# A change to a kernel

A Trainium2 kernel in Tile. Each change is traced through the code before it is run; then its result is given, and at the end why.

## The inputs

From the reference program:

~~~python
D_MODEL = 1024
BATCH = 1
SEQ = 2048
DEPTH = 1
D_INNER = D_MODEL
HEAD_DIM = 64
N_HEADS = D_INNER // HEAD_DIM
N_MIXERS = 2
GRID_W = 64
NA_ROWS = 8
NA_COLS = 16
NA_QBLOCK = 16
NA_KBLOCK = NA_QBLOCK + NA_COLS
DIL_PAIRS = ((128, 1), (512, 4), (2048, 16))
N_DIL_GROUPS = len(DIL_PAIRS)
RMS_EPS = 1e-6
NEG_INF = -1e30
kernel_name = "hybrid_natten_dilated_encoder"
_drawn_inputs = setup_inputs
def setup_inputs(seed: int = 0) -> dict:
    key = jax.random.key(seed)
    ks = jax.random.split(key, 10)
    f32 = jnp.float32
    n_in_a = 4 * D_INNER
    n_in_b = (3 * N_DIL_GROUPS + 1) * D_INNER
    return {
        "x": jax.random.normal(ks[0], (BATCH, SEQ, D_MODEL), f32),
        "norm_0": 1.0 + 0.02 * jax.random.normal(ks[1], (D_MODEL,), f32),
        "w_in_0": jax.random.normal(ks[2], (D_MODEL, n_in_a), f32) * D_MODEL ** -0.5,
        "rpb_0": 0.02 * jax.random.normal(ks[3], (N_HEADS, 2 * NA_ROWS - 1, 2 * NA_COLS - 1), f32),
        "w_out_0": jax.random.normal(ks[4], (D_INNER, D_MODEL), f32) * D_INNER ** -0.5,
        "norm_1": 1.0 + 0.02 * jax.random.normal(ks[5], (D_MODEL,), f32),
        "w_in_1": jax.random.normal(ks[6], (D_MODEL, n_in_b), f32) * D_MODEL ** -0.5,
        "w_out_1": jax.random.normal(ks[7], (D_INNER, D_MODEL), f32) * D_INNER ** -0.5,
        "norm_f": 1.0 + 0.02 * jax.random.normal(ks[8], (D_MODEL,), f32),
    }
def setup_inputs(seed=0):
    import zlib
    import numpy as np
    out = dict(_drawn_inputs(seed))
    spreads = {}
    factors = {'norm_0': 8.0, 'rpb_0': 24.106, 'norm_f': 8.985}
    for name, (base, spread) in spreads.items():
        noise = np.random.default_rng([zlib.crc32(name.encode()), seed]).standard_normal(out[name].shape)
        drawn = base * np.exp(spread * noise) if base else spread * noise
        out[name] = __import__('jax').numpy.asarray(drawn.astype(out[name].dtype))
    for name, factor in factors.items():
        out[name] = (out[name] * factor).astype(out[name].dtype)
    return out
~~~

## The kernel

This version passes the check below. Parts that the changes do not touch are left out, as marked.

~~~python
from contextlib import ExitStack
import numpy as np
import concourse.bass as bass
import concourse.tile as tile
from concourse import mybir
from concourse._compat import with_exitstack
from concourse.masks import make_identity
F32 = mybir.dt.float32
F32R = mybir.dt.float32r
BF16 = mybir.dt.bfloat16
I32 = mybir.dt.int32
AF = mybir.ActivationFunctionType
OP = mybir.AluOpType
PSUM = bass.MemoryType.PSUM
DRAM = bass.MemoryType.DRAM
S, D, H, HD = 2048, 1024, 16, 64
ROWS, GW, KH, KW = 32, 64, 8, 16
NK = D // 128
NU = 4 * D // 256
NP = H // 2
RPB_ROWS, RPB_W = 26, 32
EPS = 1e-6
ROOT = (0.703952253, 2.38924456)
ROOT_K = 2 * (2 * ROOT[0]) ** 2
# ... lines 25 to 30 stand in the diff
COL_TYPE = [0, 1, 1, 2]
TYPE_ROWS = [(0, 11), (-4, 11), (-4, 8)]
TYPE_COLS = [(0, 24), (-8, 24), (-8, 16)]
MASK_N = [[(u1 - u0) * (v1 - v0) for v0, v1 in TYPE_COLS] for u0, u1 in TYPE_ROWS]
MASK_ALL = sum(sum(n) for n in MASK_N[:2])
LAST_ALL = sum(MASK_N[2])
KINDS = {"q": 0, "k": 4, "v": 8, "g": 12}
def mask_table():
    out = []
    for t, (u0, u1) in enumerate(TYPE_ROWS):
        T = (0, 1, 3)[t]
        for c, (v0, v1) in enumerate(TYPE_COLS):
            C = (0, 1, 3)[c]
            half, qr, col, strip, kr, kc = np.ogrid[:2, T * 8:T * 8 + 8, :8, :(v1 - v0) // 8, T * 8 + u0:T * 8 + u1, :8]
            qc = C * 16 + half * 8 + col
# ... lines 46 to 49 left out
            out.append(np.where(ok, 0.0, NEG).astype(np.float32).reshape(128, -1))
    return np.concatenate(out, axis=1)
def strips(C):
    out = []
    for s in range(KEY_COLS[C][0] // 8, KEY_COLS[C][1] // 8):
        halves = [h for h in range(2) if abs(2 * C + h - s) <= 1]
        out.append((s, s - KEY_COLS[C][0] // 8, halves[0] * 64, len(halves) * 64))
    return out
@with_exitstack
def build(ctx, tc, x, xr, xt, wg, rpb, last, w_out, n0, nf, masks, out):
    nc = tc.nc
    ctx.enter_context(tc.manual_schedule())
    dram = ctx.enter_context(tc.tile_pool(name="dram", bufs=1, space=DRAM))
    qd = [dram.tile([128, S], F32, name=f"qd{p}") for p in range(NP)]
    kd = [dram.tile([128, S], F32, name=f"kd{p}") for p in range(NP)]
    sgd = [dram.tile([128, S], F32, name=f"sgd{p}") for p in range(NP)]
    vd = [dram.tile([4, S, 128], F32, name=f"vd{u}") for u in range(2)]
    ogd = [dram.tile([128, 4, NP, 128], F32, name=f"ogd{T}") for T in range(4)]
# ... lines 68 to 72 left out
    wp = pool("wp", 8)
    raw = pool("raw", 6)
    kp = pool("kp", 2)
    qp = pool("qp", 2)
    vp = pool("vp", 2)
    vhalf = []
    def vh(shape, dt, nm):
        if not vhalf:
            t = vp([128, 1024], dt, nm)
            vhalf.extend((t[:, :512], t[:, 512:]))
        return vhalf.pop(0)
    sp = pool("sp", 2)
    xp = pool("xp", 8)
    mkp = pool("mkp", 1)
    pt = pool("pt", 1)
    mp = pool("mp", 10)
    ep = pool("ep", 2)
    def sixths():
        t = pt([128, 3072], F32R, "sixths")
        return [t[:, i * 512:i * 512 + 512] for i in range(6)]
    lp = pool("lp", 1)
    ev = pool("ev", 8)
    rbp = pool("rbp", 3)
    tiny = ctx.enter_context(tc.tile_pool(name="tiny", bufs=6))
    banks = ctx.enter_context(tc.tile_pool(name="banks", bufs=8, space=PSUM))
    def bank(n, name):
        return banks.tile([128, n], F32, name=name, tag="bank")
    z = ev([128, 512], BF16, "z")
    nc.vector.memset(z, 0.0)
    zp = bank(512, "zp")
    for _ in range(8):
# ... lines 104 to 111 left out
    g0 = one.tile([128, NK], F32, name="g0")
    accs = [one.tile([128, 512], F32, name=f"acc{i}") for i in range(2)]
    nc.scalar.dma_start(g0, n0)
    def rsqrt(y, m, n):
        h = tiny.tile([128, 8], I32, name="h")[:, :n]
        a = tiny.tile([128, 8], F32, name="a")[:, :n]
        nc.vector.tensor_scalar(h, m.bitcast(I32), 1, None, op0=OP.arith_shift_right)
        nc.vector.tensor_scalar(y.bitcast(I32), h, -1, 0x5F3759DF, op0=OP.mult, op1=OP.add)
        for _ in range(3):
            nc.vector.tensor_tensor(a, y, y, OP.mult)
            nc.vector.scalar_tensor_tensor(a, a, -0.5, m, op0=OP.mult, op1=OP.mult)
            nc.vector.scalar_tensor_tensor(y, a, 1.5, y, op0=OP.add, op1=OP.mult)
    MK = []
    def load_masks():
        MK.append(mkp([128, MASK_ALL], BF16, "mk"))
# ... lines 127 to 130 left out
    woh, wol = {}, {}
    def load_item(it):
        kind, a, b = it
        t = raws[it] = raw([128, 512], F32, "raw")
        asked_at[it] = now()
        if kind == "x":
            nc.sync.dma_start(t, xt[a * 128:(a + 1) * 128, b * 512:(b + 1) * 512])
        elif kind == "w":
            nc.sync.dma_start(t, wg[a[0], :, 512 * b:512 * b + 512])
        else:
            nc.sync.dma_start(t, w_out[a * 128:(a + 1) * 128, b * 512:(b + 1) * 512])
# ... lines 142 to 209 left out
    units_two = [(k, j) for j in range(3) for k in "kqg"]
# ... lines 211 to 218 left out
    items, seen = [], set()
# ... lines 220 to 227 left out
    clock = [0.0]
    runs = [0]
    def now():
        return clock[0] + 26 * runs[0]
# ... lines 232 to 252 left out
        for _ in range(n):
# ... lines 254 to 264 left out
        while it in items[state["used"]:]:
# ... lines 266 to 273 left out
    def store(key, lag, f):
        n = len(later)
        while n and later[n - 1][0] > clock[0] + lag:
            n -= 1
        later.insert(n, (clock[0] + lag, key, f))
    def due(n):
        clock[0] += n
        while later and later[0][0] <= clock[0]:
            later.pop(0)[2]()
    written = set()
    def must(*keys):
        assert all(k in written for k in keys), keys
        for n in range(len(later) - 1, -1, -1):
            if later[n][1] in keys:
                for _ in range(n + 1):
                    later.pop(0)[2]()
                break
# ... lines 291 to 294 left out
    def give(kind, hp, c, t, bank_=False):
        while sum(e[1][0] in "kqg" for e in later) > 1:
# ... lines 297 to 299 left out
        to, at = (lambda o: lay(kind, o), of(kind, t)) if bank_ else (lambda o: o, t)
# ... lines 301 to 332 left out
        nc.scalar.activation(v, p, AF.Copy, scale=rth[:, t:t + 1] if t < 8 else 0.5)
# ... lines 334 to 336 left out
    order7 = (1, 6, 2, 7, 5, 4, 3)
    uses = {1: ("A11", "B11"), 2: ("A12", "B21"), 3: ("S4", "B22"), 4: ("A22", "T4"),
            5: ("S1", "T1"), 6: ("S2", "T2"), 7: ("S3", "T3")}
    quarter = {"A11": 0, "A12": 1, "A21": 2, "A22": 3}
    def seven_products(us, c0, X1, also):
        seq = [(n, P) for n in range(len(us)) for P in order7]
        last = len(us) - 1
        A, F, B, U = {}, {}, {}, {}
# ... lines 345 to 350 left out
        def form(n, P):
            src = A[n, uses[P][0]]
# ... lines 353 to 360 left out
        def product(n, P):
# ... lines 362 to 366 left out
            for k in range(4):
                c = slice(k * 128, k * 128 + 128)
                for m in range(3):
                    nc.tensor.matmul(B[n, P], t[:, int(m == 2), c], x[k][int(m == 1)],
                                     start=P in (1, 6, 5) and k == 0 and m == 0, stop=k == 3 and m == 2,
                                     skip_group_check=True)
# ... lines 373 to 377 left out
        def add(n, i, P):
# ... lines 379 to 401 left out
        def run():
            then = []
            for i, (n, P) in enumerate(seq):
                product(n, P)
                kind, j = us[n]
                now, then = then, []
# ... lines 408 to 434 left out
    def load_x(c0, f, k, to, cols=slice(0, 512)):
# ... lines 436 to 447 left out
    def load_v0(u, a, b, t=None, cols=slice(0, 512), by=nc.sync):
        key = u, a, b
        if key not in VR:
# ... lines 451 to 453 left out
    def split_v(u, a, b, ks=(0, 1), by=None, fresh=True):
# ... lines 455 to 485 left out
    def stage_one():
# ... lines 487 to 489 left out
        spot = mkp([128, 3, 512], F32, "spot")
        land = {f: [p([128, n], F32, "land")[:, :512] for _ in range(4)]
                for f, p, n in (("x22", xp, 512), ("x11", vh, 512))}
        land["x12"] = [kp([128, 960], F32, "land")[:, :512] for _ in range(2)] + [xp([128, 512], F32, "land") for _ in range(2)]
        sixth = sixths()
        land["x21"] = [spot[:, k] for k in range(3)] + [lp([128, 512], F32, "land")]
        slots = [(mp, 512)] * 8 + [(sp, 512)] * 2 + sixth[:2] + [(vh, 512)] * 4
# ... lines 497 to 499 left out
        def split(f, t, k, scale=None):
# ... lines 501 to 667 left out
        def t4():
# ... lines 669 to 673 left out
        def slot(*is_):
            return lambda: [ahead(i, -1) for i in is_]
        def t1(*ks):
            return lambda: [split("T1", land["x12"][k], k, "x11") for k in ks]
        v = lambda t: lambda: evac_v(1, t, ps[t])
        tile_v(4, some("T2", "x11", 0, 1, 2, 3))
        tile_v(5, v(4), t4, slot(-9), some("T3", "x22", 0, 1))
        tile_v(6, v(5), some("T3", "x22", 2, 3), slot(-8, -7))
        tile_v(7, v(6), lambda: diagonal(0), some("T4", "x21", 0), slot(-6))
        tile_v(0, v(7), lambda: spread_rstd(0), some("T4", "x21", 1), lambda: diagonal(1))
        tile_v(1, v(0), lambda: spread_rstd(1), t1(0, 1, 2))
        tile_v(2, v(1), t1(3), some("T4", "x21", 2, 3))
# ... lines 686 to 697 left out
    def stage_two():
        x12, x11, x21 = L2["x12"], L2["x11"], L2["x21"]
        x22 = [xp([128, 512], F32, "land") for _ in range(4)]
        sixth = sixths()
        for k in range(4):
            load_x(2, "x22", k, x22[k])
        slots = {"T2": [(mp, 512)] * 8,
                 "T3": [(sp, 512)] * 2 + sixth[:5] + [(lp, 512)],
                 "T4": [(vh, 512)] * 4 + [(mp, 512)] * 2 + [sixth[5], (qp, 512)]}
        def also(n, i):
            if n == 0:
                if i == 0:
                    load_ahead()
                    load_e(0, 0, xp)[0]()
                elif i == 1:
                    load_e(0, 0, xp)[1]()
                    load_masks()
                elif i == 2:
                    for f in load_e(order[1][0], 0, homes=accs):
# ... lines 717 to 726 left out
        ahead, run = seven_products(units_two, 2, X2, also)
# ... lines 728 to 734 left out
        def block(f, x, *ks):
            def g():
                if f not in X2:
                    X2[f] = [(xs([128, 512], F32R, "h"), xs([128, 512], F32R, "l")) for _ in range(4)]
                for k in ks:
# ... lines 740 to 748 left out
        def t123(*ks):
            def g():
                for k in ks:
                    a, b, c = x11[k], x12[k], x22[k]
                    nc.vector.tensor_tensor(c, c, b, OP.subtract)
                    nc.vector.tensor_tensor(b, b, a, OP.subtract)
                    nc.vector.tensor_tensor(a, a, c, OP.add)
            return g
        def t4(*ks):
            def g():
                for k in ks:
                    nc.vector.tensor_tensor(x21[k], x21[k], x11[k], OP.subtract)
            return g
        def form(f, x, *ks):
            def g():
                for k in ks:
                    h, l = (place_of(a) for a in slots[f][2 * k:2 * k + 2])
                    X2.setdefault(f, []).append((h, l))
                    split_to(h, l, x[k], None)
            return g
        def t1(*ks):
            def g():
                for k in ks:
                    split_to(*X2["B12"][k], x12[k], None)
                X2["T1"] = X2["B12"]
            return g
        pair(0, (8, 9), both(w(0, 3), lambda: spread_rstd(3)), both(lw(1, 0), block("B12", x12, 0, 1)), block("B12", x12, 2, 3),
             block("B22", x22, 0, 1))
        pair(0, (10, 11), both(v(0, 8, 9), block("B22", x22, 2, 3)), t123(0), t123(1), lw(1, 1))
        pair(0, (12, 13), v(0, 10, 11), t123(2), t123(3), both(t4(0, 1, 2, 3), lw(1, 2)))
        pair(0, (14, 15), both(v(0, 12, 13), w(1, 0)), both(w(1, 1), lw(1, 3)), w(1, 2), w(1, 3))
        pair(1, (12,), v(0, 14, 15), form("T2", x11, 0), form("T2", x11, 1))
        pair(1, (13,), both(v(1, 12), form("T2", x11, 2)), form("T2", x11, 3))
        pair(1, (14,), both(v(1, 13), form("T3", x22, 0)), form("T3", x22, 1))
        pair(1, (15,), both(v(1, 14), lambda: ahead(-9, -1)), form("T3", x22, 2), form("T3", x22, 3))
        pair(1, (8,), both(v(1, 15), lambda: ahead(-8, -1)), t1(0), t1(1), lambda: ahead(-7, -1))
        pair(1, (9,), both(v(1, 8), t1(2)), t1(3), lambda: ahead(-6, -1), form("T4", x21, 0))
        pair(1, (10,), both(v(1, 9), form("T4", x21, 1)), form("T4", x21, 2), form("T4", x21, 3))
        pair(1, (11,), both(v(1, 10), lambda: ahead(-5)), lambda: ahead(-4), both(lambda: ahead(-3), lambda: ahead(-2)),
             both(lambda: ahead(-1), v(1, 11)))
        for k in range(4):
            hh[k, 2], hl[k, 2] = X2["B11"][k]
            hh[k, 3], hl[k, 3] = X2["B12"][k]
            hh[4 + k, 2], hl[4 + k, 2] = X2["B21"][k]
            hh[4 + k, 3], hl[4 + k, 3] = X2["B22"][k]
        run()
    def projections():
        for n, (kind, j, ph, c) in enumerate(halves):
            state["half"] = n
            w = (KINDS[kind] + j, ph)
            for a in range(2):
                if n == len(halves) - 5 and a == 0:
                    for k in range(RES_EARLY):
                        load_res(*turns_[k])
                if n == len(halves) - 1:
                    if a == 0:
                        load_og(0)
                        load_og(1)
                    else:
                        store(("og0",), 9, lambda: split_og(0))
                consume(1)
                p = yield from group(w, a, c, n)
                state["event"] = clock[0]
# ... lines 812 to 818 stand in the diff
    lastp = {T: p for p, T in order}
    def slot(T, p):
        return 7 if p == lastp[T] else p - (p > lastp[T])
    def width(C):
        return KEY_COLS[C][1] - KEY_COLS[C][0]
    def load_k(p, T):
        r0, r1 = KEY_ROWS[T]
        n = (r1 - r0) * GW
        must(*[("k", p, c) for c in range(r0 // 8, (r1 + 7) // 8)])
        def keys():
            t = kp([128, 960], F32, "kt")
# ... lines 830 to 832 left out
    def load_q(p, T):
        must(("q", p, T))
        def queries():
            QT[p, T] = qp([128, 512], F32, "q")
            nc.sync.dma_start(QT[p, T], qd[p][:, T * 512:T * 512 + 512])
        return queries
    def load_v(p, T):
        r0, r1 = KEY_ROWS[T]
        must(*[("v", p // 4, t) for t in range(r0 // 2, (r1 + 1) // 2)])
# ... lines 842 to 844 left out
    def load_sg(p, T):
        must(("g", p, T))
        SG[p, T] = sp([128, 512], F32, "sgt")
        nc.sync.dma_start(SG[p, T], sgd[p][:, T * 512:T * 512 + 512])
    def load_e(p, ty, pool_=None, homes=None):
        r0, r1 = (4, 15) if ty == 0 else (0, 15)
        def rows(s):
            t = (homes[s] if homes else (pool_ or ep)([128, 512], F32, "e"))[:, :480]
# ... lines 853 to 855 left out
    def bias(p, ty, cty):
        m0 = sum(sum(n) for n in MASK_N[:ty]) + sum(MASK_N[ty][:cty])
# ... lines 858 to 860 left out
        for s in range(2):
            t = mp([128, 512], F32, "em")[:, :n]
            EM[p, ty, cty, s] = t
            (nc.gpsimd if attending[0] or not s else nc.vector).tensor_tensor(
                sh(t), E[p, s][:, u0 + 4:u1 + 4, v0 + 8:v1 + 8].rearrange("p u (s v) -> p s u v", v=8), sh(MK[0][:, m0:m0 + n]), OP.add)
    def load_last(p):
        if p % 2:
            ts = [mp([128, 512], F32, "em") for _ in range(6)]
        else:
            m = mkp([128, 1536], F32, "em")
            e = [ep([128, 512], F32, "em") for _ in range(2)]
            ts = [m[:, :288], m[:, 288:576], m[:, 576:960], m[:, 960:1344], e[0], e[1]]
        fs = []
        at = 0
        for cty, n in enumerate(MASK_N[2]):
            for s in range(2):
                EM[p, 2, cty, s] = t = ts.pop(0)[:, :n]
                fs.append(lambda t=t, a=at, n=n, s=s: nc.sync.dma_start(t, last[2 * p + s, :, a:a + n]))
            at += n
        return fs
    X, PT, O, ST = {}, {}, {}, {}
    def scores(i, between=None):
        p, T, cs = pairs[i]
# ... lines 884 to 886 left out
        for C in cs:
            c0, c1 = KEY_COLS[C]
            qs = slice(C * 128, C * 128 + 128)
            pst = [bank((r1 - r0) * (c1 - c0), f"s{s}") for s in range(2)]
            for s in range(2):
                a = slice(s * 64, s * 64 + 64)
                nc.tensor.matmul(pst[s], qt[a, qs], kt[a, :r1 - r0, c0:c1].rearrange("p r (s c) -> p s r c", c=8), start=True, stop=True)
            got.append((C, pst))
        ST[i] = st = tiny.tile([128, 12], F32, name="st")
        for j, (C, pst) in enumerate(got):
            n = (r1 - r0) * width(C)
            X[i, C] = [xp([128, 512], F32, f"x{s}")[:, :n] for s in range(2)]
            for s in range(2):
                o = 2 * j + s
                nc.vector.tensor_tensor_reduce(X[i, C][s], pst[s], EM[p, ROW_TYPE[T], COL_TYPE[C], s], -1.0, 1e38,
                                               OP.add, OP.min, st[:, o:o + 1])
            if between and j == 0:
                between()
            for s in range(2):
                o = 2 * j + s
                nc.scalar.activation(X[i, C][s], X[i, C][s], AF.Exp, bias=st[:, o:o + 1], scale=-1.0,
                                     accum_out=st[:, 4 + o:5 + o])
    def normalise(i, both=False, between=None):
        st = ST.pop(i)
        nc.vector.reciprocal(st[:, 8:12], st[:, 4:8])
        for j, C in enumerate(pairs[i][2]):
            if j and between:
                between()
            for s in range(2):
                o = 8 + 2 * j + s
                if both and j:
                    nc.scalar.activation(X[i, C][s], X[i, C][s], AF.Copy, scale=st[:, o:o + 1])
                else:
                    nc.gpsimd.tensor_scalar(X[i, C][s], X[i, C][s], st[:, o:o + 1], 1.0, op0=OP.mult, op1=OP.mult)
    def split(C):
        return [b for b in strips(C) if b[3] == 128], [b for b in strips(C) if b[3] == 64]
    def places(m):
        p, T = order[m]
        put, at = {}, [1024, 1024]
        for C in range(4):
            full, part = split(C)
            for b, blk in enumerate(full):
# ... lines 929 to 931 left out
            for blk in part:
                for s in range(2):
                    h = blk[2] // 64
                    put[C, blk[0], s, h] = at[h]
                    at[h] += 64
        return put
    def turns(m):
        p, T = order[m]
        k = 8 * (KEY_ROWS[T][1] - KEY_ROWS[T][0])
        put = places(m)
        PT[m] = t = pt([128, 3072], F32, "pta").rearrange("p (h c) -> p h c", h=2)
        banks_ = {}
        def copy(b):
            w = (512, 512, 384)[b]
            for h in range(2):
                (nc.vector.tensor_copy if h else lambda o, i_: nc.scalar.activation(o, i_, AF.Copy))(
                    t[:k, h, b * 512:b * 512 + w], banks_[b, h][:k, :w])
        for b in range(2):
            for h in range(2):
                banks_[b, h] = bank(512, f"ph{h}")
            if b == 0:
                banks_[2, 0], banks_[2, 1] = bank(384, "ph0"), bank(384, "ph1")
            lists = [[], []]
            for C in (2 * b, 2 * b + 1):
                full, part = split(C)
                for blks in (full, part):
                    for blk in blks:
                        for s in range(2):
                            for h in range(2):
                                if (C, blk[0], s, h) in put:
                                    lists[h].append((put[C, blk[0], s, h], C, s, blk[1] * k))
            for h in range(2):
                lists[h].sort()
            for n in range(max(len(l) for l in lists)):
                for h in range(2):
                    if n < len(lists[h]):
                        o, C, s, at = lists[h][n]
                        q = slice(64 * h, 64 * h + 64)
                        nc.tensor.transpose(banks_[o // 512, h][:k, o % 512:o % 512 + 64], X[2 * m + b, C][s][q, at:at + k], ident[q, q])
# ... lines 971 to 973 left out
    def values(i):
        p, T, cs = pairs[i]
        k = 8 * (KEY_ROWS[T][1] - KEY_ROWS[T][0])
        put = places(i // 2)
        if cs[0] == 0:
            O[p, T] = bank(512, "o")
# ... lines 980 to 982 left out
        for C in cs:
            X.pop((i, C))
            full, part = split(C)
            for b, (strip, _, q0, nq) in enumerate(full + part):
                for s in range(2):
                    h = slice(q0 // 64, (q0 + nq) // 64)
                    at = put[C, strip, s, h.start]
                    to = o[s * 64:s * 64 + 64, C * 128 + q0:C * 128 + q0 + nq]
                    nc.tensor.matmul(to.rearrange("d (h q) -> d h q", q=64) if nq > 64 else to,
                                     vt[:k, strip, s * 64:s * 64 + 64], t[:k, h, at:at + 64] if nq > 64 else t[:k, h.start, at:at + 64],
                                     start=b == 0, stop=b == len(full + part) - 1, skip_group_check=True)
        if cs[1] == 3:
            del VT[p, T]
            og = ev([128, 512], F32, "og")
            nc.vector.tensor_tensor(og, o, SG.pop((p, T)), OP.mult)
            def keep():
# ... lines 999 to 1011 stand in the diff
        for j in range(2):
            nc.sync.dma_start(accs[j], bass.AP(tensor=nf.tensor, offset=nf.offset + 512 * j,
                                               ap=[[0, 128], [1, 512]]))
            store(("nf", j), 36, lambda j=j: nc.scalar.activation(accs[j], accs[j], AF.Copy, scale=float(D) ** 0.5 * NF_SCALE))
# ... lines 1016 to 1035 stand in the diff
    def split_og(n):
        t = G[n]
# ... lines 1038 to 1058 stand in the diff
                nc.vector.tensor_tensor(y[:, s], ps[:, s], xr[:, s], OP.add)
            for k, s in enumerate(cut):
                to = st[:, (j if k == 0 else 5):(j if k == 0 else 5) + 1]
                nc.scalar.activation(xr[:, s], y[:, s], AF.Square, scale=0.5 ** 0.5, accum_out=to)
            if j == 0:
                nc.vector.tensor_scalar(st[:, 6:7], st[:, 0:1], 0.5 * D * EPS, None, op0=OP.add)
# ... lines 1065 to 1071 stand in the diff
            return
        nc.vector.tensor_tensor(y, ps, xr, OP.add)
        def square():
            nc.scalar.activation(xr, y, AF.Square, scale=0.5 ** 0.5, accum_out=st[:, j:j + 1])
            squared[0] += 1
        store(("y", n, j), 5, square)
    def finish(n):
        y, st = Y[n]
        h, r, a = st[:, 2:3], st[:, 3:4], st[:, 4:5]
        def root():
# ... lines 1082 to 1087 stand in the diff
            nc.vector.tensor_scalar(r.bitcast(I32), a.bitcast(I32), -1, 0x5EDFFFF9, op0=OP.mult, op1=OP.add)
            nc.vector.scalar_tensor_tensor(a, r, h, r, op0=OP.mult, op1=OP.mult)
            nc.vector.scalar_tensor_tensor(r, a, 0.5 * ROOT[1], r, op0=OP.subtract, op1=OP.mult)
            nc.vector.scalar_tensor_tensor(a, r, h, r, op0=OP.mult, op1=OP.mult)
            nc.vector.scalar_tensor_tensor(a, a, 10 / (3 * ROOT_K), a, op0=OP.subtract, op1=OP.mult)
            nc.vector.scalar_tensor_tensor(r, a, 5 / ROOT_K ** 2, r, op0=OP.add, op1=OP.mult)
        def scale():
            if n == tiles - 1:
                nc.scalar.activation(y[0], y[0], AF.Copy, scale=r)
                nc.vector.tensor_scalar(y[1], y[1], r, None, op0=OP.mult)
            else:
                for j in range(2):
                    nc.vector.scalar_tensor_tensor(y[j], y[j], r, late["nf"][j], op0=OP.mult, op1=OP.mult)
        def send():
            for j in range(2):
                (nc.scalar if n == tiles - 1 and j == 0 else nc.sync).dma_start(
                    out[n * 128:n * 128 + 128, 512 * j:512 * j + 512], y[j])
        if ended[0]:
            store(("y", n), 12, root)
            store(("y", n), 24, scale)
            store(("y", n), 44, send)
        else:
            roots.append((clock[0] + 8, n, root, scale, send))
    roots = []
    ended = [False]
    def run_roots(most=99):
        while roots and most and (roots[0][0] <= clock[0] or ended[0]):
            most -= 1
            _, n, root, scale, send = roots.pop(0)
# ... lines 1117 to 1130 stand in the diff
        if rows_due():
            split_og(n)
            ready["split"] += 1
            return True
    def outputs():
        loaded_at = late["loaded_at"] = {0: -1e9, 1: -1e9}
        def more_rows():
            load_res(*turns_[ready["res"]])
# ... lines 1139 to 1145 stand in the diff
            if ready["res"] < min(squared[0] + RES_BUFS, k + 3, len(turns_)):
# ... lines 1147 to 1153 stand in the diff
            while n >= ready["loaded"]:
                ahead(k)
# ... lines 1156 to 1163 stand in the diff
            who = {slot(n // 4, q): q for q in range(NP)}
            for i in range(NK):
                gh, gl = G[n][i]
                q = who[i]
                while (q, j) not in woh:
                    consume(1, True)
                if k < 6 and i % 2 == 0:
                    consume(1)
                nc.tensor.matmul(p, gh, woh[q, j], start=(i == 0), stop=False)
                yield 1
                nc.tensor.matmul(p, gl, woh[q, j], start=False, stop=False)
                yield 1
                nc.tensor.matmul(p, gh, wol[q, j], start=False, stop=(i == NK - 1))
                yield 1
                ahead(k, i)
            while k >= ready["res"]:
                more_rows()
            add_rows(n, j, p)
# ... lines 1182 to 1187 stand in the diff
    first = 16
    amount[0] -= first / 2
    amount[1] += first
# ... lines 1191 to 1197 stand in the diff
    alive = [True]
    def feed(n, calm=0):
        credit[0] += n
        while credit[0] > 0 or credit[0] > -calm_debt and clock[0] - state["event"] < calm:
            if alive[0]:
                got = next(fill, None)
                if got is None:
                    alive[0] = False
                    continue
            else:
                got = next(outs, None)
                if got is None:
                    due(max(credit[0], 0.0))
# ... lines 1211 to 1213 left out
            due(got)
    def later_loads(fs, lag, step):
        for k, f in enumerate(fs):
            store(("load",), lag + k * step, f)
    def all_loads():
        while any(e[1][0] == "load" for e in later):
            later.pop(0)[2]()
    def next_sums(m):
        return next((n for n in range(m + 1, cycles) if order[n][1] < 2), None)
    def begin(m):
        all_loads()
# ... lines 1225 to 1230 stand in the diff
            nx = order[m + 1]
            later_loads([load_q(*nx), load_k(*nx)], 7, 5)
            if nx[1] == 3:
                later_loads(load_last(nx[0]), 15, 1.5)
        if m == 0:
            bias(0, 0, 2)
            tables(1, 0, 1)
    def tables(m, *ctys):
        p, T = order[m]
# ... lines 1240 to 1244 left out
    attending[0] = True
    for m in range(cycles + 1):
        a = amount[m] - 8
        begin(m)
        feed(8)
        if m:
            due_here = []
            quiet[0] = True
            if a < 12 and m > 8 and m % 2:
# ... lines 1254 to 1259 stand in the diff
                run_roots(1)
            for k in range(3):
                if m == 1 and k == 2:
                    pass
                elif a > 12 or not any(due_here) and (k < 1 or k < 2 and m > 8 and m % 2 == 0):
                    got = split_rows()
                    due_here.append(got)
                    if not got:
                        consume(1, turn=True)
                    elif a < 12 and m % 2 == 0 and len(items) - state["used"] == 8:
# ... lines 1270 to 1275 stand in the diff
        feed(a * 0.4, 8 if a > 12 else 4)
        sums = next_sums(m) == m + 1
        if m:
            turns(m - 1)
            first_sums = m + 2 if m + 2 in pair_steps else m + 1 if sums and m + 1 not in pair_steps else None
            if first_sums:
                after = tiny.tile([128, 12], F32, name="st")
                nc.gpsimd.tensor_scalar(after[:88, 0:1], PT[m - 1][:88, 1, 0:1], ones[:88, 0:1], 1.0, op0=OP.mult, op1=OP.mult)
                tables(first_sums, 0, 1)
# ... lines 1285 to 1290 stand in the diff
                tables(m + 1, 2)
            if m == 0:
                feed(first)
            scores(2 * m + 1, lambda: normalise(2 * m))
            if m == 0:
                consume(2, turn=True)
        if m:
            values(2 * m - 2)
            values(2 * m - 1)
        runs[0] += 1
        for n in range(2, 24):
            if n < 8 and m == n - 2 or n == 8 and m == 5 or n in pair_steps and m == n - 3:
                for f in load_e(order[n][0], ROW_TYPE[order[n][1]], homes=accs if n >= 8 and n % 4 == 0 else None):
                    f()
        if m == 20:
            late_loads()
    ended[0] = quiet[0] = True
# ... lines 1308 to 1313 stand in the diff
    import ml_dtypes
    from concourse.bass_utils import run_bass_kernel_spmd as _run
    x = np.asarray(inputs["x"]).reshape(S, D)
    xp = x.reshape(4, 8, 8, 8, D).transpose(0, 2, 1, 3, 4).reshape(S, D)
    xc = x.reshape(ROWS, 8, 8, D).transpose(0, 2, 1, 3).reshape(S, D)
    pad = np.zeros((H, RPB_ROWS, RPB_W), np.asarray(inputs["rpb_0"]).dtype)
    pad[:, 6:6 + 2 * KH - 1, :2 * KW - 1] = np.asarray(inputs["rpb_0"])
    pad = pad.reshape(H, -1)
    spread = np.stack([pad[:, (9 - r) * RPB_W + 7 - c:][:, :480] for h in range(0, 16, 8) for r in range(8) for c in range(h, h + 8)],
# ... lines 1323 to 1325 left out
    last, at = [], MASK_ALL
    for (v0, v1), n in zip(TYPE_COLS, MASK_N[2]):
        t = spread.reshape(H, 128, 15, 32)[:, :, u0 + 4:u1 + 4, v0 + 8:v1 + 8]
        t = t.reshape(H, 128, u1 - u0, (v1 - v0) // 8, 8).transpose(0, 1, 3, 2, 4).reshape(H, 128, n)
        last.append(np.where(masks[:, at:at + n] == 0, t, np.float32(NEG)))
        at += n
    w = np.asarray(inputs["w_in_0"]).reshape(NK, 128, NU, 256).transpose(2, 1, 0, 3)
    wg = np.array([w[u] if KINDS["v"] <= u < KINDS["g"] else w[u].reshape(128, NK, 2, 128).transpose(0, 2, 1, 3).reshape(128, NK, 256)
                   for u in range(NU)]).reshape(NU, 128, 2 * D)
    arrays = {
        "x": np.ascontiguousarray(xp),
        "xr": np.ascontiguousarray(xc),
# ... lines 1338 to 1340 left out
        "last": np.ascontiguousarray(np.concatenate(last, axis=2)),
        "w_out": np.ascontiguousarray(np.asarray(inputs["w_out_0"])),
        "n0": np.ascontiguousarray(np.asarray(inputs["norm_0"]).reshape(NK, 128).T),
# ... lines 1344 to 1347 left out
    args = [nc.dram_tensor(f"in_{n}_dram", a.shape, mybir.dt.from_np(a.dtype), kind="ExternalInput").ap()
            for n, a in arrays.items()]
    args.append(nc.dram_tensor("out_0_dram", (S, D), F32, kind="ExternalOutput").ap())
    with tile.TileContext(nc) as tc:
        build(tc, *args)
    r = _run(nc, [{f"in_{n}_dram": a for n, a in arrays.items()}], core_ids=[0])
    y = r.results[0]["out_0_dram"].reshape(4, 8, 8, 8, D).transpose(0, 2, 1, 3, 4)
    return np.ascontiguousarray(y).reshape(1, S, D)
~~~

## The check

Each version is built for the chip and then run in the instruction-level simulator with its race detector on. The run must end, and the outputs must be finite and agree with the reference within bounds. A version can fail by a data race, a semaphore race, a deadlock, NaN or inf, wrong values, a read of memory that it has not written, or a refusal by the build. The simulator fills memory that was never written with NaN and refuses most reads of bytes that still belong to an earlier tile. Tile gives a tile its slot at its first write; tiles of one tag take their slots in the order in which the code first writes them, while other ready work may be reordered; a deadlock over slots is found when the kernel is built.

## Change 1, to the kernel above

~~~diff
--- before.py
+++ after.py
@@ -25,6 +25,7 @@
 NF_SCALE = -2 * ROOT[0] * 0.375 * ROOT_K ** 2
 NEG = -1e30
 RES_BUFS, RES_EARLY = 3, 1
+PLAIN = 6
 KEY_ROWS = [(0, 11), (4, 19), (12, 27), (20, 32)]
 KEY_COLS = [(0, 24), (8, 40), (24, 56), (40, 64)]
 ROW_TYPE = [0, 1, 1, 2]
@@ -812,7 +813,7 @@
                 give(kind, 2 * j + a, c, p, True)
             state["done_halves"] = n + 1
     KT, VT, QT, EM, SG, E = {}, {}, {}, {}, {}, {}
-    LAST, stored_at = {}, {}
+    stored_at = {}
     order = [(p, 0) for p in range(NP)] + [(p, T) for p in range(NP) for T in (1, 2)] + [(p, 3) for p in range(NP)]
     pairs = [(p, T, (h, h + 1)) for p, T in order for h in (0, 2)]
     N = len(pairs)
@@ -999,13 +1000,6 @@
                 nc.sync.dma_start(ogd[T][:, :, slot(T, p)], og.rearrange("p (i q) -> p i q", i=4))
                 written.add(("og", p, T))
                 stored_at[p, T] = clock[0]
-            def direct():
-                t = lp([128, 512], F32R, "last")
-                LAST[T] = h, l = t[:, :256], t[:, 256:]
-                nc.scalar.activation(h, og[:, :256], AF.Copy)
-                nc.vector.tensor_tensor(l, og[:, :256], h.bitcast(F32), OP.subtract)
-            if T == 3 and p == lastp[T]:
-                store(("last", T), 2, direct)
             store(("og", p, T), 4, keep)
     late = {}
     def late_loads():
@@ -1016,20 +1010,14 @@
         late["nf"] = accs
     RES, G, Y = {}, {}, {}
     tiles = S // 128
-    def parts(n):
-        T, i = divmod(n, 4)
-        return NK - 1 if T == 3 and i < 2 else NK
     def og_ready(n):
         T = n // 4
-        return all(("og", p, T) in written and clock[0] - stored_at[p, T] >= 12 for p in range(NP)
-                   if slot(T, p) < parts(n))
-    def whole(n):
-        return parts(n) == NK or n // 4 in LAST
+        return all(("og", p, T) in written and clock[0] - stored_at[p, T] >= 12 for p in range(NP))
     def load_og(n):
         T, i = divmod(n, 4)
-        must(*[("og", p, T) for p in range(NP) if slot(T, p) < parts(n)])
+        must(*[("og", p, T) for p in range(NP)])
         G[n] = t = wp([128, NK, 128], F32, "ograw")
-        nc.sync.dma_start(t[:, :parts(n)], ogd[T][:, i, :parts(n)])
+        nc.sync.dma_start(t, ogd[T][:, i])
     def load_res(n, j):
         RES[n, j] = rbp([128, 512], F32, "xr")
         nc.sync.dma_start(RES[n, j], x[n * 128:n * 128 + 128, 512 * j:512 * j + 512])
@@ -1038,21 +1026,18 @@
         state["event"] = clock[0]
         h, l = wp([128, NK, 128], F32R, "gh"), wp([128, NK, 128], F32R, "gl")
         for j in range(2):
-            s = slice(4 * j, min(4 * j + 4, parts(n)))
+            s = slice(4 * j, 4 * j + 4)
             nc.scalar.activation(h[:, s], t[:, s], AF.Copy)
             nc.vector.tensor_tensor(l[:, s], t[:, s], h[:, s].bitcast(F32), OP.subtract)
-        G[n] = [(h[:, i], l[:, i]) for i in range(parts(n))]
-        if parts(n) < NK:
-            q = slice(n % 4 * 128, n % 4 * 128 + 128)
-            G[n].append((LAST[n // 4][0][:, q], LAST[n // 4][1][:, q]))
+        G[n] = [(h[:, i], l[:, i]) for i in range(NK)]
     squared = [0]
     def add_rows(n, j, ps):
         xr = RES.pop((n, j))
         state["event"] = clock[0]
-        if j == 0:
-            Y[n] = [], tiny.tile([128, 8], F32, name="st3")
-        y, st = (raw if j else ev)([128, 512], F32, "y"), Y[n][1]
-        Y[n][0].append(y)
+        if n not in Y:
+            Y[n] = [None, None], tiny.tile([128, 8], F32, name="st3")
+        y, st = (raw if j and n < 3 else ev)([128, 512], F32, "y"), Y[n][1]
+        Y[n][0][j] = y
         if n == tiles - 1:
             cut = [slice(0, 256), slice(256, 512)] if j else [slice(0, 512)]
             for s in cut:
@@ -1065,7 +1050,7 @@
                 nc.scalar.activation(st[:, 7:8], st[:, 6:7], AF.Sqrt)
             else:
                 nc.vector.tensor_scalar(st[:, 7:8], st[:, 1:2], st[:, 6:7], None, op0=OP.add)
-            w = (raw if j else ev)([128, 512], F32, "yw")
+            w = ev([128, 512], F32, "yw")
             nc.vector.scalar_tensor_tensor(w, y, 0.5 ** 0.5 / NF_SCALE, late["nf"][j], op0=OP.mult, op1=OP.mult)
             Y[n][0][j] = w
             squared[0] += 1
@@ -1082,6 +1067,12 @@
             if n == tiles - 1:
                 nc.scalar.activation(h, st[:, 5:6], AF.Sqrt, bias=st[:, 7:8], scale=1.0)
                 nc.vector.reciprocal(r, h)
+                return
+            if ended[0]:
+                nc.vector.tensor_scalar(h, st[:, 0:1], st[:, 1:2], 0.5 * D * EPS, op0=OP.add, op1=OP.add)
+                nc.scalar.activation(h, h, AF.Sqrt)
+                nc.vector.reciprocal(r, h)
+                nc.vector.tensor_scalar(r, r, 0.5 ** 0.5 / NF_SCALE, None, op0=OP.mult)
                 return
             nc.vector.tensor_scalar(h, st[:, 0:1], st[:, 1:2], 0.5 * D * EPS, op0=OP.add, op1=OP.add)
             nc.vector.tensor_scalar(a.bitcast(I32), h.bitcast(I32), 1, None, op0=OP.arith_shift_right)
@@ -1117,14 +1108,14 @@
             root()
             store(("y", n), 18, scale)
             store(("y", n), 36, send)
-    turns_ = [(0, 0), (1, 0), (2, 0), (0, 1), (1, 1), (2, 1)] + [(n, j) for n in range(3, tiles) for j in range(2)]
+    turns_ = [(0, 0), (1, 0), (2, 0), (0, 1), (1, 1), (2, 1)] + [(n, j) for n in range(3, PLAIN) for j in range(2)]
     place = {}
     for k, (n, j) in enumerate(turns_):
         place.setdefault(n, k)
     ready = dict(loaded=2, split=1, res=RES_EARLY)
     def rows_due():
         n = ready["split"]
-        return (n < ready["loaded"] and "turn" in ready and place[n] <= ready["turn"] + 3 and now() - late["loaded_at"][n] >= 40 and whole(n) \
+        return (n < ready["loaded"] and "turn" in ready and place[n] <= ready["turn"] + 3 and now() - late["loaded_at"][n] >= 40 \
                 and sum(1 if hasattr(g, "rearrange") else 2 for g in G.values()) <= 6)
     def split_rows():
         n = ready["split"]
@@ -1139,7 +1130,7 @@
             ready["res"] += 1
         def ahead(k, i=0):
             n = ready["loaded"]
-            if n < tiles and place[n] <= k + 4 and og_ready(n):
+            if n < PLAIN and place[n] <= k + 4 and og_ready(n):
                 load_og(n)
                 loaded_at[n] = now()
                 ready["loaded"] += 1
@@ -1147,7 +1138,7 @@
                 more_rows()
             n = ready["split"]
             ready["turn"] = k
-            if ended[0] and n < ready["loaded"] and place[n] <= k + 2 and now() - loaded_at[n] >= 28 and whole(n):
+            if ended[0] and n < ready["loaded"] and place[n] <= k + 2 and now() - loaded_at[n] >= 28:
                 split_og(n)
                 ready["split"] += 1
         for k, (n, j) in enumerate(turns_):
@@ -1156,8 +1147,6 @@
                 if n >= ready["loaded"]:
                     yield None
             while n >= ready["split"]:
-                while not whole(ready["split"]):
-                    yield None
                 split_og(ready["split"])
                 ready["split"] += 1
             p = bank(512, "po")
@@ -1182,6 +1171,146 @@
             if j == 1:
                 del G[n]
                 finish(n)
+    PAIRS = [(n, n + 1) for n in range(PLAIN, tiles - 2, 2)] + [(tiles - 1, tiles - 2)]
+    A, F, B, U, R, T4 = {}, {}, {}, {}, {}, {}
+    quarters = {"B11": (0, 0), "B12": (0, 1), "B21": (1, 0), "B22": (1, 1)}
+    def load_quarter(f, k, to):
+        r, c = quarters[f]
+        R[f, k] = to
+        nc.sync.dma_start(to, w_out[(4 * r + k) * 128:(4 * r + k + 1) * 128, c * 512:c * 512 + 512])
+    def land_first():
+        spot = mkp([128, 3, 512], F32, "land")
+        homes = [spot[:, 0]] + [ep([128, 512], F32, "land") for i in range(2)] + [mp([128, 512], F32, "land") for _ in range(4)]
+        homes.append(kp([128, 960], F32, "land")[:, :512])
+        which = [(f, k) for k in range(2) for f in ("B22", "B12", "B11")] + [("B22", 2), ("B12", 2)]
+        return [lambda w=w, h=h: load_quarter(*w, h) for w, h in zip(which, homes)]
+    def land_rest():
+        homes = [mp([128, 512], F32, "land") for _ in range(6)] + [kp([128, 960], F32, "land")[:, :512], sp([128, 512], F32, "land")]
+        which = [("B11", 2)] + [(f, 3) for f in ("B22", "B12", "B11")] + [("B21", k) for k in range(4)]
+        for w, h in zip(which, homes):
+            load_quarter(*w, h)
+    def sums_of(f, ks):
+        for k in ks:
+            if f == "T3":
+                nc.gpsimd.tensor_tensor(R["B22", k], R["B22", k], R["B12", k], OP.subtract)
+            elif f == "T1":
+                nc.vector.tensor_tensor(R["B12", k], R["B12", k], R["B11", k], OP.subtract)
+            elif f == "T2":
+                R["T2", k] = qp([128, 512], F32, "t2") if k == 3 else lp([128, 512], F32, "t2") if k == 0 else vh([128, 512], F32, "t2")
+                nc.gpsimd.tensor_tensor(R["T2", k], R["B11", k], R["B22", k], OP.add)
+            else:
+                nc.vector.tensor_tensor(R["B21", k], R["B21", k], R["T2", k], OP.subtract)
+    TF = {}
+    plain_of = {"B11": (0, 0), "B21": (1, 0), "B22": (1, 1)}
+    def split_quarter(f, ks, homes):
+        src = {"T1": "B12", "T2": "T2", "T3": "B22", "T4": "B21"}[f]
+        for k in ks:
+            t, h = R[src, k], homes.pop(0)
+            l = t.bitcast(F32R)
+            nc.scalar.activation(h, t, AF.Copy)
+            nc.vector.tensor_tensor(l, t, h.bitcast(F32), OP.subtract)
+            TF.setdefault(f, []).append((h, l))
+    def load_rows_of(m, f):
+        n, half = PAIRS[m][int(f[1]) - 1], int(f[2]) - 1
+        T, i = divmod(n, 4)
+        must(*[("og", p, T) for p in range(NP) if slot(T, p) // 4 == half])
+        A[m, f] = raw([128, 512], F32, "raw")
+        nc.sync.dma_start(A[m, f].rearrange("p (k q) -> p k q", k=4), ogd[T][:, i, 4 * half:4 * half + 4])
+    def form_rows(m, P):
+        src = A[m, uses[P][0]]
+        F[m, P] = t = wp([128, 2, 512], F32R, "f")
+        nc.scalar.activation(t[:, 0], src, AF.Copy)
+        nc.vector.tensor_tensor(t[:, 1], src, t[:, 0].bitcast(F32), OP.subtract)
+    def sum_rows(m, f):
+        a, b, o = {"S1": ("A21", "A22", OP.add), "S2": ("S1", "A11", OP.subtract),
+                   "S3": ("A11", "A21", OP.subtract), "S4": ("A12", "S2", OP.subtract)}[f]
+        A[m, f] = xp([128, 512], F32, "s") if f in ("S1", "S2") else A[m, {"S3": "A21", "S4": "A12"}[f]]
+        nc.gpsimd.tensor_tensor(A[m, f], A[m, a], A[m, b], o)
+    def load_rest_of(m, j, k):
+        n = PAIRS[m][j]
+        RES[n, k] = (qp if (j, k) == (1, 0) else rbp)([128, 512], F32, "xr")
+        nc.sync.dma_start(RES[n, k], x[n * 128:n * 128 + 128, 512 * k:512 * k + 512])
+    def rows_product(m, P):
+        n0, n1 = PAIRS[m]
+        if P in (1, 6, 5):
+            B[m, P] = bank(512, "py")
+            for Q in {1: (2,), 6: (7, 4), 5: (3,)}[P]:
+                B[m, Q] = B[m, P]
+        t = F.pop((m, P))
+        f = uses[P][1]
+        for k in range(4):
+            c = slice(k * 128, k * 128 + 128)
+            xh, xl = TF[f][k]
+            for i, (a, b) in enumerate(((0, xh), (0, xl), (1, xh))):
+                nc.tensor.matmul(B[m, P], t[:, a, c], b, start=P in (1, 6, 5) and k == 0 and i == 0, stop=k == 3 and i == 2,
+                                 skip_group_check=True)
+                due(1)
+        if P == 1:
+            U[m, 1] = ep([128, 512], F32, "p1")
+            nc.scalar.activation(U[m, 1], B[m, 1], AF.Copy)
+        elif P == 2:
+            add_rows(n0, 0, B[m, 2])
+        elif P in (6, 7):
+            U[m, P] = xp([128, 512], F32, "u")
+            nc.vector.tensor_tensor(U[m, P], B[m, P], U[m, 1], OP.add)
+            to = (n0, 1) if P == 6 else (n1, 1)
+            r = RES.pop(to)
+            nc.gpsimd.tensor_tensor(U[m, P], U[m, P], r, OP.add)
+            RES[to] = U[m, P]
+            if P == 7:
+                r = RES.pop((n1, 0))
+                nc.gpsimd.tensor_tensor(U[m, 1], U[m, 1], r, OP.add)
+                RES[n1, 0] = U[m, 1]
+        elif P == 5:
+            add_rows(n1, 1, B[m, 5])
+        elif P == 4:
+            add_rows(n1, 0, B[m, 4])
+            finish(n1)
+        else:
+            add_rows(n0, 1, B[m, 3])
+            finish(n0)
+    def rows_by_seven():
+        for f, (r, c) in plain_of.items():
+            TF[f] = [(woh[4 * r + k, c], wol[4 * r + k, c]) for k in range(4)]
+        seq = [(0, 1), (1, 1), (0, 2), (1, 2)] + [(m, P) for m in (0, 1) for P in order7 if P not in (1, 2)]
+        seq += [(m, P) for m in range(2, len(PAIRS)) for P in order7]
+        at = {s: i for i, s in enumerate(seq)}
+        todo = {}
+        def on(i, f, *a):
+            todo.setdefault(i, []).append((f, a))
+        for i, s in enumerate(seq):
+            if i >= 4:
+                on(i - 3, form_rows, *s)
+        for m in range(len(PAIRS)):
+            s = at[m, 6] if m < 2 else at[m, 1]
+            first = s - (5 if m == 1 else 7)
+            if m:
+                if m == 1:
+                    names = ((first, "A21"), (first, "A22"))
+                else:
+                    names = ((first, "A21"), (first, "A22"), (first + 2, "A11"), (first + 3, "A12"))
+                for i, f in names:
+                    on(i, load_rows_of, m, f)
+                for i, f in ((2, "S1"), (2, "S2"), (2, "S3"), (3, "S4")) if m == 1 else ((4, "S1"), (4, "S2"), (5, "S3"), (7, "S4")):
+                    on(first + i, sum_rows, m, f)
+            for d, j, k in ((-2, 0, 1), (-2, 0, 0), (-1, 1, 1), (0, 1, 0)):
+                if m > 1:
+                    on(s + d, load_rest_of, m, j, k)
+                elif (j, k) != (0, 0) and (m, j, k) != (0, 0, 1):
+                    on(s + d, load_rest_of, m, j, k)
+        for f in ("S1", "S2", "S3", "S4"):
+            sum_rows(0, f)
+        for i, (m, P) in enumerate(seq):
+            rows_product(m, P)
+            if i == 0:
+                split_quarter("T1", range(4), [wol[k, 1] for k in range(4)])
+            if i == 1:
+                t = pt([128, 3072], F32R, "t4")
+                split_quarter("T4", range(4), [t[:, k * 512:k * 512 + 512] for k in range(4)])
+            for d in sorted(todo):
+                if d <= i:
+                    for f, a in sorted(todo.pop(d), key=lambda e: e[0] is form_rows):
+                        f(*a)
     cycles = len(order)
     dense, end_of_it = 16.5, 24
     amount = [dense] * 25
@@ -1191,7 +1320,7 @@
     for m in range(8, 24):
         amount[m] += 1.5 if m % 2 == 0 else -1.5
     calm_debt = 3
-    amount += [(96 * (12 - len(units_two)) + 546 - sum(amount) - first - end_of_it) / (cycles - 25)] * (cycles - 25) + [end_of_it]
+    amount += [(96 * (12 - len(units_two)) + 48 * PLAIN - sum(amount) - first - end_of_it) / (cycles - 25)] * (cycles - 25) + [end_of_it]
     fill = projections()
     outs = outputs()
     credit = [0.0]
@@ -1225,6 +1354,12 @@
         quiet[0] = False
         if m >= 1:
             later_loads([lambda: load_sg(*order[m - 1])], 1, 0)
+        if m == cycles - 1:
+            later_loads(land_first(), 1, 1)
+        if m == cycles:
+            later_loads([land_rest], 4, 0)
+            later_loads([lambda f=f, i=i: load_rows_of(i, f) for f in ("A11", "A12") for i in range(2)], 6, 0.5)
+            later_loads([lambda f=f: load_rows_of(0, f) for f in ("A21", "A22")], 10, 0.5)
         if m < cycles:
             later_loads([lambda: load_v(*order[m])], 4, 0)
         if m + 1 < cycles:
@@ -1254,6 +1389,9 @@
                 normalise(2 * m - 1, True, lambda: due_here.append(split_rows() or consume(1, turn=True)))
             else:
                 normalise(2 * m - 1, True)
+            if m == cycles:
+                sums_of("T3", range(4))
+                sums_of("T2", range(4))
             if a > 12:
                 run_roots()
             elif not rows_due():
@@ -1270,6 +1408,8 @@
                         feed(a * 0.2)
                         consume(1, turn=True)
                 feed(a * 0.2)
+            if m == cycles:
+                sums_of("T1", (0, 1))
         else:
             feed(a * 0.6)
         quiet[0] = False
@@ -1285,6 +1425,8 @@
         if m == cycles:
             all_loads()
             feed(6)
+            for s in ((0, 1), (1, 1), (0, 2), (1, 2)):
+                form_rows(*s)
         else:
             scores(2 * m)
             if sums:
@@ -1308,6 +1450,14 @@
     store(("roots",), 8, run_roots)
     while next(outs, 0) != 0:
         due(1)
+    for e in ((0, 0, 0), (1, 0, 0), (0, 0, 1)):
+        load_rest_of(*e)
+    sums_of("T1", (2, 3))
+    for ks in ((0, 1), (2, 3)):
+        sums_of("T4", ks)
+        split_quarter("T2", ks, [R["B11", k].bitcast(F32R) for k in ks])
+    split_quarter("T3", range(4), [woh[k, 1] for k in range(4)])
+    rows_by_seven()
     due(1e9)
 def kernel(**inputs):
     import concourse.bacc as _bacc
~~~

### Trace

1. Inventory, in diff order.
- `PLAIN = 6` is added; `LAST`, `direct`, `parts` and `whole` go, so `lp` loses its "last" tile.
- `load_og` and `split_og` now take all 8 blocks.
- `add_rows` makes Y on first visit; `y` comes from `ev` except for j=1, n<3; `w` comes from `ev`.
- `root` gains a Sqrt path when `ended[0]`.
- `turns_` and `ahead` stop at tile 5.
- A seven-product block for tiles 6..15 is added, using `mkp`, `ep`, `mp`, `kp`, `sp`, `qp`, `lp`, `vh`, `pt`, `raw`, `wp`, `xp`, `rbp` and PSUM tag "bank".
- The `amount` formula uses `48 * PLAIN`.
- `begin` gets quarter and row loads at m=31 and m=32; the loop gets `sums_of` and `form_rows`; the tail calls `rows_by_seven`.

2. Plain part. `turns_` has 6 + 3*2 = 12 turns of 24 matmuls, 288 = 48*6, matching the new `amount` term. After tile 5, `rows_due` stops at `n < ready["loaded"]` (6 < 6 is false), so `place[6]` is never looked up. The removed `whole` waits guarded only the partial T=3 tiles, and `must` in `load_og` now names all eight p. That is consistent.

3. Is the contraction order right without `who`? `lastp[T]` is 7 for each T, because each T group in `order` ends at p=7. `slot(T, p)` is therefore p, and `4 * r + k` matches the blocks of `ogd`. Closed by `lastp = {T: p for p, T in order}`.

4. Algebra. T3 = B22-B12 in place, then T2 = B11+T3, T1 = B12-B11, T4 = B21-T2.
- Bank 1 holds P1+P2, which is C11.
- U6 = P6+P1. U7 = P6+P7+P1, read before P4 joins that bank.
- C21 is bank 6+7+4 plus `U[m, 1]`, which already contains the residual.
- C22 is P5 plus U7. C12 is P5+P3 plus U6.

The negated T4 fits the plus sign. T2 is read by the T4 sums before `split_quarter("T2", ...)` overwrites it, and B11 is read by T1 (2, 3) before that too. Values hold.

5. Start flags. `start` is set on the first matmul of P 1, 6 and 5 only. Each has its own bank, and no second start falls into an open group. The Trainium skill (PSUM page) says a matmul without `first_mm` adds where the bit is set, which P2, P7, P4 and P3 rely on.

6. Normalisation. h = 0.5*(sum + D*EPS); `r = 0.5**0.5 / (NF_SCALE * sqrt(h))`; nf carries sqrt(D)*NF_SCALE. The product is nf/sqrt(mean+eps), as needed. Squares have lag 5, root has 12.

7. Schedule of `seq`: 4 + 10 + 21 = 35 entries. For m=0, P6 is at 4, P7 at 5, P5 at 6, P4 at 7, P3 at 8. RES (7,1) is loaded after i=3 and (7,0) after i=4, before P7 pops both at 5. For m=2, s=14 and first=7: A21/A22 at 7, A11 at 9, A12 at 10, S1/S2 at 11, S3 at 12, form P2 at 13, S4 at 14. A12 is formed before S4 overwrites it. For the last pair, P3 at 34 finishes tile 15. No missing name.

8. `raw` (6): m=0 and m=1 hold A11, A12 twice plus A21, A22, exactly 6. At i=4 the two new loads take the slots of A11(0) and S3(0), whose last forms are behind. `rbp` (3) and `ev` (8, at most about 6 live) also close. `wp`: four F tiles are formed when the plain rows are nearly out and tile 5 was split turns earlier, so no ninth slot is needed.

9. Who holds the quarter homes, and how long? `which` begins (B22,0), (B12,0), (B11,0), (B22,1), (B12,1), (B11,1), (B22,2), (B12,2). `homes` begins `spot[:, 0]`, then `[ep([128, 512], F32, "land") for i in range(2)]`, then four `mp` and one `kp`. So R["B12",0] and R["B11",0] occupy the two buffers of `ep = pool("ep", 2)`. `spot` has three 512-wide parts, but only part 0 is used.

10. Are those two released before another `ep` write? `split_quarter("T1", ...)` sets `l = t.bitcast(F32R)` with t = R["B12",0]: it is the low half of T1, read by every P5 to i=32. `split_quarter("T2", ks, [R["B11", k].bitcast(F32R) for k in ks])` makes R["B11",0] the high half of T2, read by every P6 up to (4,6) at i=29. Both slots stay owned almost to the end.

11. In `rows_product(0, 1)`, at i=0: `U[m, 1] = ep([128, 512], F32, "p1")`, then `nc.scalar.activation(U[m, 1], B[m, 1], AF.Copy)`. This is a third live `ep` tile. Its first write needs a slot freed, at the earliest, by the (4,6) matmuls. Those stand behind (0,2) on PE, and (0,2) accumulates into bank B[0,1], which it may not write until the ScalarE copy has read it. The copy waits for the slot, the slot for (4,6), and (4,6) for (0,2), which waits for the copy. The cycle is closed. The `pool` helper's body is left out, so one shared tag per pool is inferred. The printed code supports it: one count per pool serves many names (`mp` "em"/"land", `ep` "e"/"em").

12. Other long holds: `mp` 4+6 = 10 of 10, `kp` 2 of 2, `sp` 1, `lp` 1, one `qp` with the other rotating for xr, one `vp` tile, `pt` 1. None of the full ones is requested again. Only `ep` is asked for beyond its count, once per pair.

13. Operands: the GpSimd additions are SBUF only, and PSUM reads are on ScalarE and VectorE, so nothing is refused there. The algebra and loads hold, so the over-subscribed `ep` tag is the one certain fault, independent of schedule, and should be found as a slot deadlock when the kernel is built.

Verdict before the run: it deadlocks (chance of passing: 4 in 100).

### Result

The version deadlocked.

~~~text
DeadlockException: Deadlock detected!
Tile p1_11133 (needed by I-11134, InstActivation from kernel.py::1250) is waiting for a slot of tag 'ep' of pool 'ep' (bufs=2); all of that tag's slots are held by land_10715, land_10716.
If the tiles on a line above must be live at the same time, raise bufs= for their tag or give some of them another tag.
  line 1501, in kernel: with tile.TileContext(nc) as tc:
~~~

## Trying a fix

Step 11 found this. The waiting `p1` is `U[m, 1]`; `land_10715` and `land_10716` are the two `ep` homes of step 9, R["B12",0] and R["B11",0]. The repair moves both quarters to the unused `spot[:, 1]` and `spot[:, 2]`, leaving both `ep` slots to `p1`.

~~~diff
--- before.py
+++ after.py
@@ -1181,5 +1181,5 @@
     def land_first():
         spot = mkp([128, 3, 512], F32, "land")
-        homes = [spot[:, 0]] + [ep([128, 512], F32, "land") for i in range(2)] + [mp([128, 512], F32, "land") for _ in range(4)]
+        homes = [spot[:, i] for i in range(3)] + [mp([128, 512], F32, "land") for _ in range(4)]
         homes.append(kp([128, 960], F32, "land")[:, :512])
         which = [(f, k) for k in range(2) for f in ("B22", "B12", "B11")] + [("B22", 2), ("B12", 2)]
~~~

Three `spot` parts, four `mp` and one `kp` still give eight homes, and no space is added because `spot` already spans 1536 columns. At most two `p1` tiles are live: `U[0, 1]` and `U[1, 1]`, the former last read at P4 of pair 0, before pair 2 begins. All three parts now share one slot lifetime, which R["B22",0] already kept long. The remaining risk is a second fault in the new block, hidden because the build stopped early. Chance of passing: 82 in 100.

The patched version was refused by the build.

~~~text
DOES NOT COMPILE: [INTERNAL_ERROR] [NCC_INLA001] Unhandled exception with message: === BIR verification failed ===
Reason: Instruction output is consumed by FP32r matmult I-11212 but is not rounded to FP32r
Instruction: I-10723
Opcode: DMACopy
Instruction Source: (DMACopy: I-10723)Source Kernel "kernel:"File "kernel.py",line 1180
Output index: 0
Argument AP:
Access Pattern: [[1536,128],[1,512]]
Offset: 0
Memory Location: {land_10714}@SB<0,158976>(128x6144)#Internal DebugInfo: <land_10714||[128, 3, 512]>
[cut]
~~~

### A second try, on top of the first

The first fault is gone: the slots close, and a hidden fault shows. I-10723 is the `load_quarter` DMA into `land_10714`, which is `spot`; offset 0 is R["B22",0]. The verifier refuses it because FP32r matmul I-11212 consumes that location. `l = t.bitcast(F32R)` puts T3's low half there, over a plain F32 landing. Every T1 to T4 low half does likewise, and T2's high half reuses `R["B11", k]`. Likely the check goes by tile, not by last writer. The message is cut. The repair must give these 20 blocks tiles that only the rounding splits write: four spare `wp` tiles for T2, then `mp` slots freed by B11 plus `lp` for T3, `mp` slots freed by B22 plus `sp` for T1, and two spare `pt` blocks plus one `vp` tile for T4.

~~~diff
--- before.py
+++ after.py
@@ -1203,9 +1203,8 @@
     TF = {}
     plain_of = {"B11": (0, 0), "B21": (1, 0), "B22": (1, 1)}
-    def split_quarter(f, ks, homes):
+    def split_quarter(f, ks, homes, lows):
         src = {"T1": "B12", "T2": "T2", "T3": "B22", "T4": "B21"}[f]
         for k in ks:
-            t, h = R[src, k], homes.pop(0)
-            l = t.bitcast(F32R)
+            t, h, l = R[src, k], homes.pop(0), lows.pop(0)
             nc.scalar.activation(h, t, AF.Copy)
             nc.vector.tensor_tensor(l, t, h.bitcast(F32), OP.subtract)
@@ -1304,8 +1303,11 @@
             rows_product(m, P)
             if i == 0:
-                split_quarter("T1", range(4), [wol[k, 1] for k in range(4)])
+                split_quarter("T1", range(4), [wol[k, 1] for k in range(4)],
+                              [mp([128, 512], F32R, "tl") for _ in range(3)] + [sp([128, 512], F32R, "tl")])
             if i == 1:
                 t = pt([128, 3072], F32R, "t4")
-                split_quarter("T4", range(4), [t[:, k * 512:k * 512 + 512] for k in range(4)])
+                v = vp([128, 1024], F32R, "tl")
+                split_quarter("T4", range(4), [t[:, k * 512:k * 512 + 512] for k in range(4)],
+                              [t[:, 2048:2560], t[:, 2560:3072], v[:, :512], v[:, 512:]])
             for d in sorted(todo):
                 if d <= i:
@@ -1454,8 +1456,10 @@
         load_rest_of(*e)
     sums_of("T1", (2, 3))
+    t2s = [wp([128, 2, 512], F32R, "t2s") for _ in range(4)]
     for ks in ((0, 1), (2, 3)):
         sums_of("T4", ks)
-        split_quarter("T2", ks, [R["B11", k].bitcast(F32R) for k in ks])
-    split_quarter("T3", range(4), [woh[k, 1] for k in range(4)])
+        split_quarter("T2", ks, [t2s[k][:, 0] for k in ks], [t2s[k][:, 1] for k in ks])
+    split_quarter("T3", range(4), [woh[k, 1] for k in range(4)],
+                  [mp([128, 512], F32R, "tl") for _ in range(3)] + [lp([128, 512], F32R, "tl")])
     rows_by_seven()
     due(1e9)
~~~

The sixteen quarter landings then feed no FP32r matmul directly. `wp` closes at four F tiles plus four T2 tiles, and later forms reuse slots of F tiles already multiplied. Each `mp`, `lp`, `sp` and `vp` request follows the last reads of an earlier tile, and no pool grows. The risks are a holder of `wp` or `vp` in a left-out line, and a fault that the verifier stopped short of. Chance of passing: 77 in 100.

The patched version passed the check.

The run confirms that moving the two quarters out of `ep` and giving the 20 blocks other homes passes together (not run on a chip). The first set alone ended the deadlock but was refused; the second set was not run alone. For the second refusal the moves satisfy the verifier: the values at the matmuls stay the same. It gives up the reuse in place. The second cause overstates "over a plain F32 landing": T2's low halves lay in tiles that `nc.gpsimd.tensor_tensor` wrote. Moving those alone is untested, as is the reading by tile.

## Why change 1 failed

The first rule comes from the message: a tile waits while all slots of its tag are held. Before the change the printed requests for `ep` were the bias tables, given up once `bias` had added the masks to them, and two tiles of `load_last`, given up once their pairs were scored, so two slots sufficed.

The second rule comes from the build's refusal: the output of a DMA from a kernel input that an FP32r matmul consumes must be rounded to FP32r. A later rounding write over the same block did not satisfy the verifier for the landing DMA. The plain path never met this in the printed lines: `split_og` reads the "ograw" landing and writes separate "gh" and "gl" tiles of type F32R. The new `split_quarter` instead rounded into the landing itself through a bitcast. Separate homes for the rounded halves remove that overlap, and the sums before them stay as they were.

On a chip. The build stops while the instructions are being ordered, so no program exists and nothing reaches a chip.

The trace in hindsight. The verdict was right, and steps 9 to 11 decided it. Recounted: 12 plain turns, 5 pairs, 4 + 10 + 21 = 35 entries, 8 homes, `mp` 4 + 6 = 10, `kp` 2 of 2. Step 11 inferred one shared tag per pool from a left-out helper, and the message settles that for `ep`.

Step 13 called `ep` "the one certain fault". The next build showed another, in the same bitcasts that step 10 had followed for their lifetime but not for the type of their first writer. The formulas of steps 4 and 6 and the order of step 7 are unchanged in the patched version, and its outputs agreed with the reference. Step 8's counts for `raw`, `rbp` and `ev` also rest on unchanged requests that closed. For `wp` the patched version asks for four more tiles and still closed.

To carry over. When a change parks long-lived operands in a pool and reuses them in place through a bitcast, follow each alias to its last reader. Then count, per tag, those tiles plus the later requests that are live at once before that reader against `bufs`. Follow each alias back to its first writer too: where a matmul reads FP32r, a tile that a plain F32 DMA filled from a kernel input, as here from `w_out`, is refused even if a rounding write came later.
